# A change to a kernel

A Trainium2 kernel in raw Bass. Each change is traced through the code before it is run; then its result is given, and at the end why.

## The inputs

From the reference program:

~~~python
D_MODEL = 1024
BATCH = 1
SEQ = 256
DEPTH = 2
N_MIXERS = 2
N_META = 16
N_HEADS = 16
QK_NOPE_DIM = 64
QK_ROPE_DIM = 32
QK_HEAD_DIM = QK_NOPE_DIM + QK_ROPE_DIM
V_HEAD_DIM = 64
Q_LORA_RANK = 384
KV_LORA_RANK = 256
ROPE_THETA = 10000.0
Q_BLOCK = 128
POOL_WINDOWS = (2, 4, 8, 16)
N_POOL_GROUPS = len(POOL_WINDOWS)
POOL_GROUP_DIM = D_MODEL // N_POOL_GROUPS
D_FF = 2816
CONV_WIDTH = 3
NORM_EPS = 1e-6
N_MLA_LAYERS = len(range(0, DEPTH, N_MIXERS))
N_POOL_LAYERS = DEPTH - N_MLA_LAYERS
DEPTH_2 = 1
GLA_HEADS = 4
GLA_DK = 64
GLA_DV = 128
GLA_QK_DIM = GLA_HEADS * GLA_DK
GLA_V_DIM = GLA_HEADS * GLA_DV
GATE_RANK = 16
GATE_NORMALIZER = 16.0
CHUNK = 64
CONV_DIM = 512
IN_SPLITS = (GLA_QK_DIM, GLA_QK_DIM, GLA_V_DIM, GLA_V_DIM, GATE_RANK, CONV_DIM, CONV_DIM, CONV_DIM)
IN_DIM = sum(IN_SPLITS)
MIX_DIM = GLA_V_DIM + CONV_DIM
FFN_HIDDEN = int(math.ceil(8 * D_MODEL / 3 / 256) * 256)
PLE_DIM = 256
_drawn_inputs = setup_inputs
def setup_inputs(seed=0):
    out = dict(first_inputs(seed))
    for name, value in second_inputs(seed + 1).items():
        if name != "x":
            out[name + "_2"] = value
    return out
def setup_inputs(seed=0):
    import zlib
    import numpy as np
    out = dict(_drawn_inputs(seed))
    spreads = {}
    factors = {'ffn_conv_b': 4.541, 'b_gate_2': 7.221, 'gn_g_2': 7.096, 'ln2_g_2': 3.187, 'ln3_g_2': 8.0}
    for name, (base, spread) in spreads.items():
        noise = np.random.default_rng([zlib.crc32(name.encode()), seed]).standard_normal(out[name].shape)
        drawn = base * np.exp(spread * noise) if base else spread * noise
        out[name] = __import__('jax').numpy.asarray(drawn.astype(out[name].dtype))
    for name, factor in factors.items():
        out[name] = (out[name] * factor).astype(out[name].dtype)
    return out
~~~

## The kernel

This version passes the check below. Parts that the changes do not touch are left out, as marked.

~~~python
from contextlib import ExitStack
import numpy as np
import concourse.bass as bass
from concourse import mybir
F32 = mybir.dt.float32
F32R = mybir.dt.float32r
I32 = mybir.dt.int32
ALU = mybir.AluOpType
ACT = mybir.ActivationFunctionType
AX = mybir.AxisListType.X
LOOPED = ("e", "fpost0", "fpost1")
P = 128
D = 1024
# ... lines 14 to 19 stand in the diff
QR, KVR = 384, 256
QC, KC = QR // P, KVR // P
TQ = 96
QT = [(0, 96), (96, 96), (192, 80)]
TT = [(0, P), (P, P), (2 * P, T1 - 2 * P)]
# ... lines 25 to 27 left out
SCALE = float(NOPE + ROPE) ** -0.5
# ... lines 29 to 36 left out
NORM_BANK, R_BANK = 6, 7
# ... lines 38 to 66 left out
FIRST_UNIT, FIRST_BLOCK, UNITS, BLOCKS = {}, {}, [], []
for _name, _units, _tiles, _blocks, _eng in STREAM:
    FIRST_UNIT[_name], FIRST_BLOCK[_name] = len(UNITS), len(BLOCKS)
    for _u in range(_units):
        _n = len(UNITS)
        for _b in range(_blocks):
            BLOCKS.append(dict(unit=_n, eng=_eng, bank=(3 * (_n % 2) + _b) % 6,
                               freed=1 + sum(1 for x in BLOCKS if x["eng"] == _eng)))
        UNITS.append(dict(name=_name, u=_u, tiles=_tiles, first=len(BLOCKS) - _blocks, blocks=_blocks))
# ... lines 76 to 80 left out
class Steps:
    def __init__(self, engine, sem, marks):
        self.engine, self.sem, self.marks = engine, sem, marks
# ... lines 84 to 91 left out
    def step(self, name=None):
        self.n += 1
        if name is not None:
            self.marks[name] = (self.engine, self.n, self.label if self.i is not None else None)
        return self.sem, 1
    def now(self):
        return self.sem, self.n if self.i is None else self.i * self.stride + self.n
def program(nc, dram, marks, final):
    ctx = ExitStack()
    with ctx:
# ... lines 102 to 106 left out
        def done(name, i=None):
            engine, n, loop = marks.get(name, ("scalar", 1, None))
            stride = marks.get(("stride", engine, loop), 1)
            if final and name not in marks:
                raise KeyError(name)
            if isinstance(i, tuple):
                i, n = i[0], n - i[1] * stride
            return step_sems[engine], n if i is None else i * stride + n
        products = sem("products")
        high_parts, low_parts_v, low_parts_g = sem("high_parts"), sem("low_parts_v"), sem("low_parts_g")
        freed = {"v": sem("freed_v"), "a": sem("freed_a")}
# ... lines 118 to 123 left out
        out_written = sem("out_written")
# ... lines 125 to 129 left out
        ones = sb("ones", [P, P])
        h = sb("h", [P, DC, T1])
        m = sb("m", [P, DC, T1])
        uh = sb("u_high", [P, DC, T1], F32R)
        ul = sb("u_low", [P, DC, T1], F32R)
        acc = sb("acc", [P, 2, 3 * P])
        sq = sb("sq", [P, 2, 3 * P])
        rows = sb("r_rows", [P, T1])
        nx = sb("norm_x", [P, 8])
# ... lines 139 to 145 left out
        ur = sb("conv_in", [P, 2, 2 + T1])
        cv = sb("conv_out", [P, 2, T1])
        xf = sb("x_full", [P, T1])
        mla = ExitStack()
        Q = sb("q_heads", [96, NH, T1], stack=mla)
        K = sb("k_heads", [96, NH, T1], stack=mla)
        V = sb("v_tokens", [96, 3, D], stack=mla)
# ... lines 153 to 187 left out
        bank = [ctx.enter_context(nc.psum_tensor(f"bank{b}", [P, 512], F32)) for b in range(8)]
        def pcol(name, j=0, n=1):
            return par[:, bass.ds(PCOLS[name] + j, n)]
# ... lines 191 to 197 left out
        def _(sp):
# ... lines 199 to 207 left out
            for name, units, tiles, _, _ in STREAM:
                n0, cols, src = FIRST_UNIT[name], tiles * P, dram["w_" + name]
# ... lines 210 to 221 left out
                else:
                    with sp.Fori(0, units // 2) as i:
                        for k in range(2):
                            n = 2 * i + (n0 + k)
                            slot_free(n)
                            sp.dma_start(raw[(n0 + k) % 2][:, 0:cols], src[2 * i + k, :, :])\
                                .then_inc(loaded[(n0 + k) % 2], 16)
                if name == "down0":
                    sp.wait_ge(*done("att out 7 low"))
                    sp.dma_start(wm[:, :, :], dram["window_means"]).then_inc(tables_in, 16)
                if name == "down1":
                    sp.wait_ge(products, through(FIRST_UNIT["pool"]))
                    sp.dma_start(lmask[:, :, :], dram["lmask"]).then_inc(tables_in, 16)
                    sp.dma_start(wgu[:, :], dram["wgu"]).then_inc(tables_in, 16)
# ... lines 236 to 246 stand in the diff
            return (j, None) if j < 2 or j >= FC - 2 else (f"k{j % 2}", (j - 2) // 2)
        def up_turns(eng, S, l, turn):
            for j in range(2):
                turn(j, up_place(j), up_place(j - 1) if j else None)
            with eng.Fori(0, (FC - 4) // 2) as i:
                S.enter(f"up{l}", i)
                for k in range(2):
                    turn(2 * i + (2 + k), (f"k{k}", i), ("k0", i) if k else ("k1", (i, 1)))
                S.leave((FC - 4) // 2)
            for j in range(FC - 2, FC):
                turn(j, up_place(j), up_place(j - 1))
        @block.tensor
        def _(pe):
# ... lines 260 to 276 left out
            def unit(n, T, xs, chunk_ready=None, middle=None, i=None, order=None):
                U = UNITS[n]
# ... lines 279 to 283 left out
                for at, k in enumerate(order or range(kc)):
# ... lines 285 to 288 left out
                    for b in range(nb):
                        hi, lo = weights(n, k * nb + b)
                        last = three(bank[BLOCKS[U["first"] + b]["bank"]][:, 0:T], hi, lo,
                                     xs[0][:, k, 0:T], xs[1][:, k, 0:T], at == 0, at == kc - 1)
                        if at == kc - 1:
                            last.then_inc(products, 1)
            def blocks_in_turn(n, T, operands, kc):
                U = UNITS[n]
                parts_ready(n)
                for b in range(U["blocks"]):
                    bank_free(U["first"] + b)
                    for k in range(kc):
                        hi, lo = weights(n, k * U["blocks"] + b)
                        rhi, rlo = operands(b, k)
                        last = three(bank[BLOCKS[U["first"] + b]["bank"]][:, 0:T], hi, lo, rhi, rlo,
                                     k == 0, k == kc - 1)
# ... lines 305 to 318 stand in the diff
                for c, out in enumerate(outs):
                    last = nc.tensor.matmul(out, ones[:, :], diag[:, c * P:c * P + out.shape[1]], start=True, stop=True)
                last.then_inc(*S.step(f"{name} rows"))
            def token_rows(b, n, at=0):
                return [bank[b][:, at + i * P:at + min((i + 1) * P, n)] for i in range(-(-n // P))]
# ... lines 324 to 329 left out
            def squares(a, n):
                return [acc[:, a, i * P:(i + 1) * P] for i in range(-(-n // P))]
            def ffn_up(l, T, sums_name):
                n0 = FIRST_UNIT[f"up{l}"]
                us = (uh, ul)
                unit(n0, T, us, u_ready(sums_name))
                norm_sums(sums_name, f"{sums_name} acc {DC - 2}", squares(0, T), True)
                unit(n0 + 1, T, us, None, lambda: norm_rows(sums_name, token_rows(R_BANK, T)))
                with pe.Fori(0, (FC - 2) // 2) as i:
                    for k in range(2):
                        unit(n0 + 2 + k, T, us, i=i)
            def ffn_down(l, T):
                n0 = FIRST_UNIT[f"down{l}"]
                def x_ready(j):
                    k, i = up_place(j + 1 if l < 2 else j)
                    pe.wait_ge(*done(f"x high {l} {k}", i))
                    pe.wait_ge(*done(f"x low {l} {k}", i))
                unit(n0, T, (xh, xl), x_ready)
                unit(n0 + 1, T, (xh, xl))
                with pe.Fori(0, (DC - 2) // 2) as i:
                    for k in range(2):
                        unit(n0 + 2 + k, T, (xh, xl), i=i)
# ... lines 352 to 376 left out
            for half in range(2):
                for t, (q0, nq) in enumerate(QT):
# ... lines 379 to 381 left out
                    for k in range(KC):
# ... lines 383 to 386 left out
                        last = nc.tensor.matmul(out, ul[:, QC + k, toks], wh[n % 2][:, at],
# ... lines 388 to 392 left out
            for s in range(-1, NH + 2):
                if s + 1 < NH:
# ... lines 395 to 398 left out
                    for out, (q0, nq) in ((X[0:96, 0:96], QT[0]), (X[0:96, 96:288], QT[1]), (Y[0:80, 0:T1], QT[2])):
                        last = nc.tensor.matmul(out, Q[:, g, q0:q0 + nq], K[:, g, 0:q0 + nq], start=True, stop=True)
                    last.then_inc(*S.step(f"scores {g}"))
                if s >= 2:
# ... lines 403 to 409 left out
                    for c, (k0, nk) in enumerate(QT):
                        last = nc.tensor.matmul(o[:, k0:T1], V[0:nk, c, g * VD:(g + 1) * VD],
# ... lines 412 to 414 left out
                if 1 <= s <= NH:
# ... lines 416 to 421 left out
                    for out, t, c in ((bank[4][0:96, 0:96], 0, 0), (bank[4][0:96, 96:192], 1, 0),
# ... lines 423 to 425 left out
                        src = Pp[0:nq, g % 2, at[t] + 96 * c:at[t] + 96 * c + nk]
                        last = nc.tensor.transpose(out, src, ident[0:nq, 0:nq])
# ... lines 428 to 441 left out
            first = UNITS[n]["first"]
            parts_ready(n)
            for half in range(2):
                for t, (t0, nt_) in enumerate(TT):
                    b = first + half * len(TT) + t
                    bank_free(b)
                    for g in range(2 * half, 2 * half + 2):
                        out = bank[BLOCKS[b]["bank"]][0:nt_, (g % 2) * 256:(g % 2) * 256 + 256]
                        for k in range(2):
# ... lines 451 to 455 left out
                            last = nc.tensor.matmul(out, ul[:, 2 * g + k, toks], wh[n % 2][:, at],
                                                    start=False, stop=k == 1)
                    last.then_inc(products, 1)
# ... lines 459 to 461 left out
            for c in range(DC):
                half, g = c // 4, c // 2
                pe.wait_ge(freed["a"], BLOCKS[first + half * len(TT) + len(TT) - 1]["freed"])
                b = first + 2 * len(TT) + c
                bank_free(b)
                for t, (t0, nt_) in enumerate(TT):
                    last = nc.tensor.matmul(bank[BLOCKS[b]["bank"]][:, t0:T1], pz[0:nt_, t, c * P:(c + 1) * P],
                                            wm[0:nt_, g, WIN_AT[t]:WIN_AT[t] + T1 - t0],
                                            start=t == 0, stop=t == len(TT) - 1)
# ... lines 471 to 480 stand in the diff
                    pe.wait_ge(*done("gate inputs"))
                else:
                    pe.wait_ge(*done(f"level {l} q"))
                    pe.wait_ge(*done(f"level {l} k"))
                    pe.wait_ge(*done(f"level {LEVEL_BEFORE[l]} kept 1"))
                qs, ks = (gq, gk) if l == DIAGONAL else (ql, kl)
                for half in range(2):
                    part = slice(64 * half, 64 * half + 64)
                    for pair in range(2):
                        for i in range(2):
# ... lines 491 to 494 left out
                            last = nc.tensor.matmul(bank[6 + half][:, o:o + P],
# ... lines 496 to 507 left out
            for pair in range(2):
                last = nc.tensor.matmul(bank[6][:, pair * SEQ:(pair + 1) * SEQ], wgu[:, pair * P:(pair + 1) * P],
                                        glr[0:16, :], start=True, stop=True)
            last.then_inc(*S.step("gate logits"))
            for v in range(2):
                n = FIRST_UNIT["gin_v"] + v
                parts_ready(n)
                for t in range(2):
# ... lines 516 to 518 left out
                    for k in range(DC):
# ... lines 520 to 522 left out
                        last = nc.tensor.matmul(out, ul[:, k, toks], wh[n % 2][:, at], start=False, stop=k == DC - 1)
                    last.then_inc(products, 1)
            def gla_out():
                pe.wait_ge(*done(f"level {LEVEL_ORDER[8]} kept 1"))
                pe.wait_ge(freed["a"], BLOCKS[FIRST_BLOCK["gin_v"] + 3]["freed"])
                for head in range(GH):
# ... lines 529 to 535 left out
                    last = nc.tensor.matmul(o[:, at + P:at + 2 * P], gv[:, 1, ch],
# ... lines 537 to 578 left out
        def _(act):
            S = Steps("scalar", step_sems["scalar"], marks)
            def high(n, i=None, first=None, middle=None):
                cols, U = UNITS[n]["tiles"] * P, UNITS[n]
                at = 16 * (n // 2 + 1)
                act.wait_ge(loaded[n % 2], at if i is None else 16 * i + at)
                if n >= 2:
                    at = through(n - 2)
                    act.wait_ge(products, at if i is None else i * 2 * UNITS[n - 2]["blocks"] + at)
                split = first_half(n) if first else 0
                if first:
                    nc.scalar.activation(wh[n % 2][:, 0:split], raw[n % 2][:, 0:split], ACT.Copy).then_inc(*S.step(first))
                if middle:
                    middle()
                nc.scalar.activation(wh[n % 2][:, split:cols], raw[n % 2][:, split:cols], ACT.Copy).then_inc(high_parts, 1)
            def block_done(b, i=None, stride=0):
                act.wait_ge(products, b + 1 if i is None else i * stride + (b + 1))
            def square(name, c, src, T, sem_and_1, k=None, i=None):
                if i is not None and name != "e":
                    act.wait_ge(*done(f"{name} acc {k}", (i, 1)))
                elif i is not None:
                    pass
                elif c >= 2 and name in LOOPED:
                    act.wait_ge(*done(f"{name} acc {c % 2}", (DC - 4) // 2))
                elif c >= 2:
                    act.wait_ge(*done(f"{name} acc {c - 2}"))
                nc.scalar.activation(sq[:, (c if k is None else k) % 2, 0:T], src, ACT.Square).then_inc(*sem_and_1)
            def u_high(name, c, T, t0, gain, k=None, i=None):
                label = c if k is None else k
                if i is not None:
                    act.wait_ge(*done(f"{name} acc {k}", (i, 1)))
                nc.scalar.activation(uh[:, c, 0:T], h[:, c, t0:t0 + T], ACT.Copy, scale=pcol(gain, c))\
# ... lines 611 to 617 stand in the diff
                    block_done(b, i, stride)
                    nc.scalar.activation(sq[:, c % 2, 0:T1], src, ACT.Square, scale=scale)\
# ... lines 620 to 629 stand in the diff
                    act.wait_ge(*done(f"x full {l} {k}", i))
                    nc.scalar.activation(xh[:, j, 0:T], xf[:, 0:T], ACT.Copy).then_inc(*S.step(f"x high {l} {k}"))
                def turn(j, place, before):
                    k, i = place
                    n = n0 + (j if i is None else 2 + int(k[1]))
                    U = UNITS[n]
                    high(n + 2, i, f"first high {l} {k}", middle=None if conv else lambda: silu(n, i, k))
                    if conv:
                        if before is not None:
                            act.wait_ge(*done(f"x full {l} {k}", i))
# ... lines 640 to 646 stand in the diff
                        if before is not None:
                            x_high(place, j - 1)
                        act.wait_ge(*done(f"taps {l} 0 {k}", i))
                        nc.scalar.activation(cv[:, 0, 0:T], cv[:, 0, 0:T], ACT.Silu).then_inc(*S.step(f"silu {l} {k}"))
                    else:
                        x_high(place, j)
                def silu(n, i, k):
                    B = BLOCKS[UNITS[n]["first"]]
                    act.wait_ge(freed["v"], B["freed"] if i is None else 4 * i + B["freed"])
                    nc.scalar.activation(cv[:, 0, 0:T], ur[:, 0, 2:2 + T], ACT.Silu).then_inc(*S.step(f"silu {l} {k}"))
                nc.scalar.activation(warm[:, :], ident[:, 0:1], ACT.Silu).then_inc(*S.step())
                up_turns(act, S, l, turn)
                if conv:
                    x_high(up_place(FC), FC - 1)
            def ffn_down(l):
                n0, b0 = FIRST_UNIT[f"down{l}"], FIRST_BLOCK[f"down{l}"]
                with act.Fori(0, (DC - 2) // 2) as i:
                    S.enter(f"down{l}", i)
                    for k in range(2):
                        post(f"fpost{l}", 2 * i + k, n0 + k, b0 + k, f"ffn_post{l}", k, i, 2)
                        high(n0 + k + 2, i)
                    S.leave((DC - 2) // 2)
                for c in range(DC - 2, DC):
                    post(f"fpost{l}", c, n0 + c, b0 + c, f"ffn_post{l}")
                    high(n0 + c + 2)
# ... lines 672 to 704 left out
            def heads_out(name, dst):
                for b in range(8):
                    block_done(FIRST_BLOCK[name] + b)
                    src = bank[BLOCKS[FIRST_BLOCK[name] + b]["bank"]]
# ... lines 709 to 716 left out
            for s in range(NH + 4):
# ... lines 718 to 726 left out
                if s < NH:
                    act.wait_ge(*done(f"neg max {s}"))
                    X, Y = bank[s % 2], bank[2 + s % 2]
                    for t, src in enumerate((X[0:96, 0:96], X[0:96, 96:288], Y[0:80, 0:T1])):
                        nq, at, w = QT[t][1], (0, 96, 288)[t], src.shape[1]
                        step = S.step(f"exp {s}")
                        nc.scalar.activation(Pp[0:nq, s % 2, at:at + w], src, ACT.Exp, bias=nb[0:nq, s % 2, t:t + 1],
                                             scale=SCALE, accum_out=sm[0:nq, s % 2, t:t + 1]).then_inc(*step)
# ... lines 735 to 753 left out
            for half in range(2):
                for t, (t0, nt_) in enumerate(TT):
                    b = FIRST_BLOCK["pool"] + half * len(TT) + t
                    block_done(b)
                    nc.scalar.activation(pz[0:nt_, t, half * 512:(half + 1) * 512], bank[BLOCKS[b]["bank"]][0:nt_, :],
                                         ACT.Copy, scale=nr[0:nt_, t:t + 1]).then_inc(freed["a"], 1)
            act.wait_ge(*done("pool gains"))
            n = FIRST_UNIT["pool"]
            for b in range(8):
                post("post1", b, n, FIRST_BLOCK["pool"] + 2 * len(TT) + b, psg[:, b:b + 1], scale=pcol("pool_scale", b))
# ... lines 764 to 771 stand in the diff
                act.wait_ge(*done(f"g h {c}"))
                u_high("g", c, T, META, "ln1")
            n = FIRST_UNIT["gin_a"]
            high(n + 2)
# ... lines 776 to 778 left out
            act.wait_ge(*S.now())
# ... lines 780 to 818 left out
            for pair in range(2):
                src = bank[6 + pair][:, :]
# ... lines 821 to 845 left out
            for b in range(8):
                block_done(FIRST_BLOCK["pproj"] + b)
                nc.scalar.activation(m[:, b, 0:T], bank[BLOCKS[FIRST_BLOCK["pproj"] + b]["bank"]][:, 0:T], ACT.Copy)\
                    .then_inc(freed["a"], 1)
            high(FIRST_UNIT["pproj"] + 2)
            ffn_up(2, T, False)
            n0, b0 = FIRST_UNIT["down2"], FIRST_BLOCK["down2"]
            with act.Fori(0, (DC - 2) // 2) as i:
                S.enter("down2", i)
                for k in range(2):
                    high(n0 + k + 2, i)
                    act.wait_ge(freed["v"], 2 * i + BLOCKS[b0 + k]["freed"])
                    u_high("e", 2 * i + k, T, META, "ln3", k, i)
                S.leave((DC - 2) // 2)
            for c in range(DC - 2, DC):
                high(n0 + c + 2)
                act.wait_ge(freed["v"], BLOCKS[b0 + c]["freed"])
# ... lines 863 to 874 stand in the diff
        @block.vector
        def _(dve):
            S = Steps("vector", step_sems["vector"], marks)
            def low(n, i=None, first=None, middle=None):
                cols, split = vector_cols(n), 0
                if first:
                    split = first_half(n)
                    dve.wait_ge(*done(first, i))
                    nc.vector.tensor_tensor(wl[n % 2][:, 0:split], raw[n % 2][:, 0:split],
                                            wh[n % 2][:, 0:split].bitcast(F32), ALU.subtract).then_inc(*S.step())
                if middle:
                    middle()
                dve.wait_ge(high_parts, n + 1 if i is None else 2 * i + (n + 1))
                nc.vector.tensor_tensor(wl[n % 2][:, split:cols], raw[n % 2][:, split:cols],
                                        wh[n % 2][:, split:cols].bitcast(F32), ALU.subtract).then_inc(low_parts_v, 1)
            def block_done(b, i=None, stride=0):
                dve.wait_ge(products, b + 1 if i is None else i * stride + (b + 1))
            def u_low(name, c, T, t0, gain, k=None, i=None):
                label = c if k is None else k
                dve.wait_ge(*done(f"{name} u high {label}", i))
                nc.vector.scalar_tensor_tensor(ul[:, c, 0:T], h[:, c, t0:t0 + T], pcol(gain, c),
                                               uh[:, c, 0:T].bitcast(F32), ALU.mult, ALU.subtract)\
# ... lines 897 to 907 stand in the diff
                nc.vector.tensor_scalar(ax, x, GUESS_A * GUESS_A, None, ALU.mult).then_inc(*S.step())
                dve.wait_ge(*S.now())
                nc.vector.tensor_scalar(y.bitcast(I32), t.bitcast(I32), -1.0, float(GUESS), ALU.mult, ALU.add)\
                    .then_inc(*S.step())
                def times_y(by):
                    dve.wait_ge(*S.now())
                    nc.vector.tensor_tensor(t, y, y, ALU.mult).then_inc(*S.step())
                    dve.wait_ge(*S.now())
                    nc.vector.tensor_tensor(t, t, by, ALU.mult).then_inc(*S.step())
                    dve.wait_ge(*S.now())
                times_y(x)
                nc.vector.scalar_tensor_tensor(y, t, -GUESS_B, y, ALU.add, ALU.mult).then_inc(*S.step())
                times_y(ax)
                nc.vector.scalar_tensor_tensor(t, t, -10.0 / 3.0, t, ALU.add, ALU.mult).then_inc(*S.step())
                dve.wait_ge(*S.now())
                nc.vector.scalar_tensor_tensor(y, t, 5.0, y, ALU.add, ALU.mult).then_inc(*S.step())
                dve.wait_ge(*S.now())
                if name in ("a1", "g"):
                    nc.vector.tensor_scalar(nr[:, 0:n], y, -GUESS_A * 3.0 / 8.0, None, ALU.mult)\
                        .then_inc(*S.step(f"{name} 1/rms"))
                if name == "a1":
                    return
                for c in range(n):
                    step = S.step(f"{name} diagonal")
                    nc.vector.tensor_scalar(diag[:, c * P:(c + 1) * P], ident[:, :], ny[:, c:c + 1],
                                            -GUESS_A * 3.0 / 8.0, ALU.mult, ALU.mult).then_inc(*step)
            def one(T, a=0):
                return [(a, a + -(-T // P), 1.0 / D)]
            def keep_rows(name, T):
                dve.wait_ge(*done(f"{name} rows"))
                nc.vector.tensor_copy(rows[:, 0:T], bank[R_BANK][:, 0:T]).then_inc(*S.step())
                dve.wait_ge(*S.now())
            def scaled(out, b, sem_and_1, T, i=None, stride=0):
                block_done(b, i, stride)
                nc.vector.tensor_tensor(out, bank[BLOCKS[b]["bank"]][:, 0:T], rows[:, 0:T], ALU.mult)\
                    .then_inc(*sem_and_1)
# ... lines 944 to 965 stand in the diff
                    dve.wait_ge(*S.now())
                    value = cv[:, 1, 0:T] if conv else ur[:, 1, 2:2 + T]
                    nc.vector.tensor_tensor(xf[:, 0:T], cv[:, 0, 0:T], value, ALU.mult)\
                        .then_inc(*S.step(f"x full {l} {k}"))
# ... lines 970 to 972 left out
                    nc.vector.tensor_tensor(xl[:, j, 0:T], xf[:, 0:T], xh[:, j, 0:T].bitcast(F32), ALU.subtract)\
                        .then_inc(*S.step(f"x low {l} {k}"))
                def turn(j, place, before):
                    k, i = place
# ... lines 977 to 984 stand in the diff
                        low(n + 2, i, f"first high {l} {k}")
                        for tap in (1, 0):
                            for hf in range(2):
                                if tap == 1:
                                    dve.wait_ge(*done(f"tap 2 {l} {hf} {k}", i))
# ... lines 990 to 996 stand in the diff
                    else:
                        def full():
                            freed_wait(b + 1, i)
                            x_full(place, place)
                        low(n + 2, i, f"first high {l} {k}", full)
                        x_low(place, j)
                up_turns(dve, S, l, turn)
                if conv:
                    x_full(up_place(FC), up_place(FC - 1))
                    x_low(up_place(FC), FC - 1)
            def ffn_down_lows(l):
                n0 = FIRST_UNIT[f"down{l}"]
                with dve.Fori(0, (DC - 2) // 2) as i:
                    for k in range(2):
                        low(n0 + k + 2, i)
                low(n0 + DC)
            nc.vector.memset(ones[:, :], 1.0).then_inc(*S.step())
            nc.vector.memset(ur[:, :, :], 0.0).then_inc(*S.step())
            nc.vector.memset(mx[:, :, :], 0.0).then_inc(*S.step())
            nc.vector.memset(sm[:, :, :], 1.0).then_inc(*S.step())
            nc.vector.memset(sq[:, :, :], 0.0).then_inc(*S.step())
# ... lines 1018 to 1054 left out
                nc.vector.tensor_tensor(dst[:, :], bank[BLOCKS[b + hf]["bank"]][:, 0:T1], ropeR[:, hf, :], ALU.mult)\
# ... lines 1056 to 1066 left out
                    nc.vector.tensor_tensor(dst[:, :], bank[BLOCKS[b + hf]["bank"]][:, 0:T1], rope[:, hf, :], ALU.mult)\
# ... lines 1068 to 1080 left out
                    nc.vector.tensor_copy(V[0:nq, t, half * 512:(half + 1) * 512], bank[BLOCKS[b]["bank"]][0:nq, :])\
                        .then_inc(freed["v"], 1)
            for s in range(NH + 4):
# ... lines 1084 to 1107 left out
                if 1 <= s <= NH:
# ... lines 1109 to 1112 left out
                    for t, w in enumerate((96, 192, T1)):
                        nq, at = QT[t][1], (0, 96, 288)[t]
                        step = S.step(f"probs {g}")
                        nc.vector.tensor_scalar(Pp[0:nq, p, at:at + w], Pp[0:nq, p, at:at + w], rc[0:nq, p, t:t + 1],
                                                None, ALU.mult).then_inc(*step)
# ... lines 1118 to 1121 left out
                                            ALU.subtract).then_inc(*S.step(f"att out {pair} low"))
            for u in range(3):
                low(FIRST_UNIT["wo"] + u + 2)
            add_post("post0", "f0", "ffn_pre0", T1, 0, FIRST_UNIT["wo"] + 5)
            ffn_up(0, T1, True, "f0")
# ... lines 1127 to 1134 stand in the diff
            norm("g", one(T))
            keep_rows("g", T)
            n, b = FIRST_UNIT["gin_a"], FIRST_BLOCK["gin_a"]
            scaled(glr[:, :], b, (freed["v"], 1), T)
            for pair in range(2):
                block_done(b + 1 + pair)
                nc.vector.scalar_tensor_tensor(gq[:, pair * T:(pair + 1) * T], bank[BLOCKS[b + 1 + pair]["bank"]][:, 0:T],
                                               float(GDK) ** -0.5, rows[:, 0:T], ALU.mult, ALU.mult)\
                    .then_inc(freed["v"], 1)
# ... lines 1144 to 1247 left out
                        nc.vector.scalar_tensor_tensor(o, o, pcol("gn"), m[:, head, 0:T], ALU.mult, ALU.mult)\
# ... lines 1249 to 1267 left out
                nc.vector.tensor_tensor(h[:, c, META:T1], h[:, c, META:T1], bank[BLOCKS[b]["bank"]][:, 0:T], ALU.add)\
# ... lines 1269 to 1282 left out
            n0, b0 = FIRST_UNIT["down2"], FIRST_BLOCK["down2"]
            with dve.Fori(0, (DC - 2) // 2) as i:
                S.enter("down2", i)
                for k in range(2):
                    add_block(2 * i + k, b0 + k, i, 2)
                    low(n0 + k + 2, i)
                    u_low("e", 2 * i + k, T, META, "ln3", k, i)
                S.leave((DC - 2) // 2)
            for c in range(DC - 2, DC):
                add_block(c, b0 + c)
# ... lines 1293 to 1304 stand in the diff
                    dve.wait_ge(*done(f"ple gate {c}"))
                    nc.vector.tensor_tensor(cv[:, b, 0:T], cv[:, b, 0:T], m[:, c, 0:T], ALU.mult).then_inc(*S.step())
                    dve.wait_ge(*S.now())
                    nc.vector.tensor_tensor(h[:, c, META:T1], h[:, c, META:T1], cv[:, b, 0:T], ALU.add)\
                        .then_inc(*S.step(f"out h {c}"))
                dve.wait_ge(*S.now())
            norm("out", one(T))
            dve.wait_ge(*done("out rows"))
            for c in range(DC):
                nc.vector.scalar_tensor_tensor(m[:, c, 0:T], h[:, c, META:T1], pcol("lnf", c), bank[R_BANK][:, 0:T],
                                               ALU.mult, ALU.mult).then_inc(*S.step(f"final {c}"))
        @block.gpsimd
        def _(pool):
            S = Steps("pool", step_sems["pool"], marks)
            def low(n, i=None):
                at = slice(vector_cols(n), UNITS[n]["tiles"] * P)
                pool.wait_ge(high_parts, n + 1 if i is None else 2 * i + (n + 1))
                nc.gpsimd.tensor_tensor(wl[n % 2][:, at], raw[n % 2][:, at], wh[n % 2][:, at].bitcast(F32),
                                        ALU.subtract).then_inc(low_parts_g, 1)
            def clear(after, T=T1):
                pool.wait_ge(*done(f"{after} sums"))
                nc.gpsimd.memset(acc[:, 0, 0:T], 0.0).then_inc(*S.step())
            def add_square(name, c, T, ready, a=0, k=None):
                label = c if k is None else k
                pool.wait_ge(*ready)
                pool.wait_ge(*S.now())
                step = S.step(f"{name} acc {label}")
                nc.gpsimd.tensor_tensor(acc[:, a, 0:T], acc[:, a, 0:T], sq[:, label % 2, 0:T], ALU.add).then_inc(*step)
            def up_lows(l):
                n0 = FIRST_UNIT[f"up{l}"]
                with pool.Fori(0, (FC - 2) // 2) as i:
                    for k in range(2):
# ... lines 1337 to 1353 stand in the diff
                add_square("a0", c, T1, done(f"a0 sq {c}"))
            low(0)
            low(1)
            clear("a0")
            low(2)
            for j in range(QC + KC):
                pool.wait_ge(*done(f"latent sq {j}"))
                pool.wait_ge(*S.now())
                step = S.step("kv squares" if j == QC + KC - 1 else f"latent acc {j}")
                a = 0 if j < QC else 1
                nc.gpsimd.tensor_tensor(acc[:, a, 0:T1], acc[:, a, 0:T1], sq[:, j % 2, 0:T1], ALU.add).then_inc(*step)
# ... lines 1365 to 1367 left out
            for u in range(4):
                for c in range(2 * u, min(2 * u + 2, DC - 1)):
                    add_square("post0", c, T1, done(f"post0 sq {c}"))
                low(FIRST_UNIT["wo"] + u + 2)
            clear("post0")
            for c in range(DC - 1):
# ... lines 1374 to 1380 stand in the diff
            clear("a1")
            for b in range(DC - 1):
                add_square("post1", b, T1, done(f"post1 sq {b}"))
# ... lines 1384 to 1393 stand in the diff
                add_square("g", c, T, done(f"g sq {c}"))
            for n in range(FIRST_UNIT["gin_a"] + 2, FIRST_UNIT["gin_c"] + 6):
                low(n)
            clear("g")
            for u in range(4):
                low(FIRST_UNIT["wout"] + u + 2)
                for c in range(2 * u, min(2 * u + 2, DC - 1)):
                    add_square("f2", c, T, done(f"f2 sq {c}"))
# ... lines 1402 to 1404 left out
            n0 = FIRST_UNIT["down2"]
# ... lines 1406 to 1425 left out
def _layout(x):
# ... lines 1427 to 1452 left out
    for l, up, down in ((0, f("ffn_w_up")[0], f("ffn_w_down")[0]), (1, f("ffn_w_up")[1], f("ffn_w_down")[1]),
                        (2, f("w_gate_upffn_2")[0], f("w_down_2")[0])):
# ... lines 1455 to 1462 left out
    conv = [np.r_[o[6] + j * P:o[6] + (j + 1) * P, o[7] + j * P:o[7] + (j + 1) * P, o[5] + j * P:o[5] + (j + 1) * P]
# ... lines 1464 to 1473 left out
    par.update(q_norm=f("mla_q_norm")[0], kv_norm=f("mla_kv_norm")[0], pool_scale=f("pool_scale")[0],
               ln1=f("ln1_g_2")[0], ln2=f("ln2_g_2")[0], ln3=f("ln3_g_2")[0], lnf=f("lnf_g_2"),
               b_gate=f("b_gate_2")[0], conv2=f("conv_w_2")[0], gn=f("gn_g_2")[0])
# ... lines 1477 to 1490 left out
        for i, (t0, n) in enumerate(TT):
# ... lines 1492 to 1503 left out
    for final in (False, True):
        nc = bacc.Bacc("TRN2", target_bir_lowering=False, num_devices=1)
        dram = {name: nc.dram_tensor(f"{name}_dram", a.shape, mybir.dt.from_np(a.dtype), kind="ExternalInput").ap()
                for name, a in arrays.items()}
# ... lines 1508 to 1512 left out
~~~

## The check

Each version is built for the chip and then run in the instruction-level simulator with its race detector on. The run must end, and the outputs must be finite and agree with the reference within bounds. A version can fail by a data race, a semaphore race, a deadlock, NaN or inf, wrong values, a read of memory that it has not written, or a refusal by the build. The simulator fills memory that was never written with NaN and refuses most reads of bytes that still belong to an earlier tile. The race detector takes semaphore waits and drains, with what follows from them, as order. Queue order serves between TensorE's matmuls and transposes, except in the row-tile case below; on another engine it does not order a compute instruction's write after an earlier compute instruction's read, whatever the distance. It also counts as data races, when nothing orders them, two engines on one PSUM bank and 32-partition quadrant, reads included; two matmuls from different row tiles of one tiling mode into one bank and quadrant; and two Pool instructions in which different Q7 cores both read or both write the same 16 partitions, the cores being counted from each operand's start partition. A wait on an engine's compute instruction covers its earlier compute instructions. Most reads of SBUF or PSUM bytes last written under another tensor's name are refused, padding included.

## Change 1, to the kernel above

~~~diff
--- before.py
+++ after.py
@@ -14,6 +14,7 @@
 DC = D // P
 META, SEQ = 16, 256
 T1 = META + SEQ
+HISTORY = 2
 FF = 2816
 FC = FF // P
 NH, NOPE, ROPE, VD = 16, 64, 32, 64
@@ -236,11 +237,10 @@
                 if name == "wout":
                     sp.wait_ge(*done("conv y low 3"))
                     sp.dma_start(cv[:, :, 0:SEQ], dram["p_t"]).then_inc(p_in, 16)
-            for c in range(2):
-                sp.wait_ge(*done(f"final {4 * c + 3}"))
-                sp.dma_start(dram["out"][:, 4 * c:4 * c + 4, :], m[:, 4 * c:4 * c + 4, 0:SEQ])\
-                    .then_inc(out_written, 16)
-            sp.wait_ge(out_written, 32)
+            for c in range(0, DC, 2):
+                sp.wait_ge(*done(f"final {c + 1}"))
+                sp.dma_start(dram["out"][:, c:c + 2, :], m[:, c:c + 2, 0:SEQ]).then_inc(out_written, 16)
+            sp.wait_ge(out_written, 16 * DC // 2)
         def first_half(n):
             return vector_cols(n) // P // 2 * P
         def up_place(j):
@@ -305,14 +305,14 @@
                     last.then_inc(products, 1)
             def norm_sums(name, after, squares, last_chunk=False):
                 pe.wait_ge(*done(after))
+                for c, x in enumerate(squares):
+                    last = nc.tensor.matmul(bank[NORM_BANK][:, c:c + 1], x, ones[:, 0:1], start=True, stop=True)
                 if last_chunk:
+                    last.then_inc(*S.step(f"{name} first sums"))
                     pe.wait_ge(*done(f"{name} sq {DC - 1}"))
-                for c, x in enumerate(squares):
-                    out = bank[NORM_BANK][:, c:c + 1]
-                    last = nc.tensor.matmul(out, x, ones[:, 0:1], start=True, stop=not last_chunk)
-                    if last_chunk:
-                        x = sq[:, (DC - 1) % 2, c * P:(c + 1) * P]
-                        last = nc.tensor.matmul(out, x, ones[:, 0:1], start=False, stop=True)
+                    for c in range(len(squares)):
+                        last = nc.tensor.matmul(bank[NORM_BANK][:, 8 + c:9 + c], sq[:, (DC - 1) % 2, c * P:(c + 1) * P],
+                                                ones[:, 0:1], start=True, stop=True)
                 last.then_inc(*S.step(f"{name} sums"))
             def norm_rows(name, outs):
                 pe.wait_ge(*done(f"{name} diagonal"))
@@ -471,10 +471,10 @@
                 last.then_inc(products, 1)
             norm_sums("post1", f"post1 acc {DC - 2}", squares(0, T1), True)
             norm_rows("post1", token_rows(R_BANK, T1))
-            ffn_up(1, T1, "f1")
-            ffn_down(1, T1)
-            norm_sums("fpost1", f"fpost1 acc {DC - 2}", squares(0, T1), True)
-            norm_rows("fpost1", token_rows(R_BANK, T1))
+            ffn_up(1, SEQ + HISTORY, "f1")
+            ffn_down(1, SEQ)
+            norm_sums("fpost1", f"fpost1 acc {DC - 2}", squares(0, SEQ), True)
+            norm_rows("fpost1", token_rows(R_BANK, SEQ))
             def level(l):
                 if l == DIAGONAL:
                     pe.wait_ge(freed["v"], BLOCKS[FIRST_BLOCK["gin_k"] + 1]["freed"])
@@ -611,7 +611,8 @@
                     .then_inc(*S.step(f"{name} u high {label}"))
                 square(name, c, h[:, c, t0:t0 + T], T, S.step(f"{name} sq {label}"), k, i)
             def post(name, c, n, b, gain, k=None, i=None, stride=0, scale=None):
-                src = bank[BLOCKS[b]["bank"]][:, 0:T1]
+                T = SEQ if name == "fpost1" else T1
+                src = bank[BLOCKS[b]["bank"]][:, 0:T]
                 if scale is not None:
                     if c >= 2:
                         act.wait_ge(*done(f"{name} acc {c - 2}"))
@@ -620,10 +621,10 @@
                         .then_inc(*S.step(f"{name} sq {c}"))
                 else:
                     block_done(b, i, stride)
-                    square(name, c, src, T1, S.step(f"{name} sq {c if k is None else k}"), k, i)
-                nc.scalar.activation(m[:, c, :], src, ACT.Copy,
+                    square(name, c, src, T, S.step(f"{name} sq {c if k is None else k}"), k, i)
+                nc.scalar.activation(m[:, c, 0:T], src, ACT.Copy,
                                      scale=gain if scale is not None else pcol(gain, c)).then_inc(freed["a"], 1)
-            def ffn_up(l, T, conv):
+            def ffn_up(l, T, conv, skip=0):
                 n0, b0 = FIRST_UNIT[f"up{l}"], FIRST_BLOCK[f"up{l}"]
                 def x_high(turn_, j):
                     k, i = turn_
@@ -640,7 +641,7 @@
                         for hf in range(2):
                             B = BLOCKS[U["first"] + hf]
                             act.wait_ge(freed["v"], B["freed"] if i is None else 4 * i + B["freed"])
-                            nc.scalar.activation(cv[:, hf, 0:T], ur[:, hf, 2:2 + T], ACT.Identity,
+                            nc.scalar.activation(cv[:, hf, 0:T], ur[:, hf, 2 + skip:2 + skip + T], ACT.Identity,
                                                  bias=pcol(f"cb{l}", hf * FC + j),
                                                  scale=pcol(f"cw{l}", (2 * 2 + hf) * FC + j))\
                                 .then_inc(*S.step(f"tap 2 {l} {hf} {k}"))
@@ -764,8 +765,8 @@
             high(n + 2)
             for c in range(DC):
                 act.wait_ge(*done(f"f1 h {c}"))
-                u_high("f1", c, T1, 0, "ffn_pre1")
-            ffn_up(1, T1, True)
+                u_high("f1", c, SEQ + HISTORY, META - HISTORY, "ffn_pre1")
+            ffn_up(1, SEQ, True, HISTORY)
             ffn_down(1)
             T = SEQ
             for c in range(DC):
@@ -863,12 +864,12 @@
                 u_high("e", c, T, META, "ln3")
             for u in range(4):
                 n = FIRST_UNIT["pgate"] + u
+                if n + 2 < len(UNITS):
+                    high(n + 2)
                 for b in range(2):
                     c = 2 * u + b
                     act.wait_ge(freed["v"], BLOCKS[FIRST_BLOCK["pgate"] + c]["freed"])
                     nc.scalar.activation(cv[:, b, 0:T], cv[:, b, 0:T], ACT.Sigmoid).then_inc(*S.step(f"ple gate {c}"))
-                if n + 2 < len(UNITS):
-                    high(n + 2)
                 for c in range(2 * u, 2 * u + 2):
                     act.wait_ge(*done(f"out h {c}"))
                     square("out", c, h[:, c, META:T1], T, S.step(f"out sq {c}"))
@@ -897,11 +898,17 @@
                     .then_inc(*S.step(f"{name} u low {label}"))
             def norm(name, slices):
                 n = slices[-1][1]
-                dve.wait_ge(*done(f"{name} sums"))
+                parts = name not in ("c", "gn")
+                dve.wait_ge(*done(f"{name} first sums" if parts else f"{name} sums"))
                 for c0, c1, inv in slices:
                     nc.vector.tensor_scalar(nx[:, c0:c1], bank[NORM_BANK][:, c0:c1], inv, EPS, ALU.mult, ALU.add)\
                         .then_inc(*S.step())
                 dve.wait_ge(*S.now())
+                if parts:
+                    dve.wait_ge(*done(f"{name} sums"))
+                    nc.vector.scalar_tensor_tensor(nx[:, 0:n], bank[NORM_BANK][:, 8:8 + n], slices[0][2], nx[:, 0:n],
+                                                   ALU.mult, ALU.add).then_inc(*S.step())
+                    dve.wait_ge(*S.now())
                 x, ax, t, y = nx[:, 0:n], nh[:, 0:n], nt[:, 0:n], ny[:, 0:n]
                 nc.vector.tensor_scalar(t.bitcast(I32), x.bitcast(I32), 1, None, ALU.arith_shift_right)\
                     .then_inc(*S.step())
@@ -944,22 +951,23 @@
             def freed_wait(b, i=None):
                 dve.wait_ge(freed["v"], BLOCKS[b]["freed"] if i is None else 4 * i + BLOCKS[b]["freed"])
             def add_post(name, nxt, gain, T, t0, unit):
-                norm(name, one(T1))
+                Tm = SEQ if name == "fpost1" else T1
+                norm(name, one(Tm))
                 low(unit)
                 dve.wait_ge(*done(f"{name} rows"))
                 for c in range(DC + 1):
                     if c < DC:
-                        nc.vector.tensor_tensor(m[:, c, :], m[:, c, :], bank[R_BANK][:, 0:T1], ALU.mult)\
+                        nc.vector.tensor_tensor(m[:, c, 0:Tm], m[:, c, 0:Tm], bank[R_BANK][:, 0:Tm], ALU.mult)\
                             .then_inc(*S.step())
                         dve.wait_ge(*S.now())
-                        nc.vector.tensor_tensor(h[:, c, :], h[:, c, :], m[:, c, :], ALU.add)\
+                        nc.vector.tensor_tensor(h[:, c, T1 - Tm:T1], h[:, c, T1 - Tm:T1], m[:, c, 0:Tm], ALU.add)\
                             .then_inc(*S.step(f"{nxt} h {c}"))
                     if c >= 1:
                         u_low(nxt, c - 1, T, t0, gain)
-            def ffn_up(l, T, conv, name):
-                n0 = FIRST_UNIT[f"up{l}"]
-                norm(name, one(T))
-                keep_rows(name, T)
+            def ffn_up(l, T, conv, name, skip=0):
+                n0, T_in = FIRST_UNIT[f"up{l}"], T + skip
+                norm(name, one(T_in))
+                keep_rows(name, T_in)
                 def x_full(place, of):
                     k, i = place
                     dve.wait_ge(*done(f"silu {l} {of[0]}", of[1]))
@@ -977,8 +985,8 @@
                     n = n0 + (j if i is None else 2 + int(k[1]))
                     b = UNITS[n]["first"]
                     dve.wait_ge(*S.now())
-                    scaled(ur[:, 0, 2:2 + T], b, (freed["v"], 1), T, i, 4)
-                    scaled(ur[:, 1, 2:2 + T], b + 1, (freed["v"], 1), T, i, 4)
+                    scaled(ur[:, 0, 2:2 + T_in], b, (freed["v"], 1), T_in, i, 4)
+                    scaled(ur[:, 1, 2:2 + T_in], b + 1, (freed["v"], 1), T_in, i, 4)
                     if conv:
                         if before is not None:
                             x_full(place, before)
@@ -990,7 +998,7 @@
                                 elif hf == 0:
                                     dve.wait_ge(*S.now())
                                 nc.vector.scalar_tensor_tensor(
-                                    cv[:, hf, 0:T], ur[:, hf, tap:tap + T], pcol(f"cw{l}", (tap * 2 + hf) * FC + j),
+                                    cv[:, hf, 0:T], ur[:, hf, skip + tap:skip + tap + T], pcol(f"cw{l}", (tap * 2 + hf) * FC + j),
                                     cv[:, hf, 0:T], ALU.mult, ALU.add).then_inc(*S.step(f"taps {l} {hf} {k}"))
                         if before is not None:
                             x_low(place, j - 1)
@@ -1127,8 +1135,8 @@
             ffn_down_lows(0)
             add_post("fpost0", "a1", "mix_pre1", T1, 0, FIRST_UNIT["down0"] + DC + 1)
             norm("a1", one(T1))
-            add_post("post1", "f1", "ffn_pre1", T1, 0, FIRST_UNIT["pool"] + 2)
-            ffn_up(1, T1, True, "f1")
+            add_post("post1", "f1", "ffn_pre1", SEQ + HISTORY, META - HISTORY, FIRST_UNIT["pool"] + 2)
+            ffn_up(1, SEQ, True, "f1", HISTORY)
             ffn_down_lows(1)
             T = SEQ
             add_post("fpost1", "g", "ln1", T, META, FIRST_UNIT["down1"] + DC + 1)
@@ -1293,12 +1301,13 @@
                 low(n0 + c + 2)
                 u_low("e", c, T, META, "ln3")
             norm("e", one(T))
+            low(FIRST_UNIT["pgate"] + 2)
             keep_rows("e", T)
             for u in range(4):
                 n = FIRST_UNIT["pgate"] + u
                 for b in range(2):
                     scaled(cv[:, b, 0:T], FIRST_BLOCK["pgate"] + 2 * u + b, (freed["v"], 1), T)
-                if n + 2 < len(UNITS):
+                if u == 1:
                     low(n + 2)
                 for b in range(2):
                     c = 2 * u + b
@@ -1337,17 +1346,17 @@
                         low(n0 + k + 2, i)
                 for j in range(FC - 2, FC):
                     low(n0 + j + 2)
-            def down(l):
+            def down(l, T):
                 n0, b0, name = FIRST_UNIT[f"down{l}"], FIRST_BLOCK[f"down{l}"], f"fpost{l}"
                 with pool.Fori(0, (DC - 2) // 2) as i:
                     S.enter(f"down{l}", i)
                     for k in range(2):
-                        add_square(name, 2 * i + k, T1, done(f"{name} sq {k}", i), k=k)
+                        add_square(name, 2 * i + k, T, done(f"{name} sq {k}", i), k=k)
                         low(n0 + k + 2, i)
                     S.leave((DC - 2) // 2)
                 for c in range(DC - 2, DC):
                     if c < DC - 1:
-                        add_square(name, c, T1, done(f"{name} sq {c}"))
+                        add_square(name, c, T, done(f"{name} sq {c}"))
                     low(n0 + c + 2)
             pool.wait_ge(*done("constants"))
             for c in range(DC - 1):
@@ -1374,7 +1383,7 @@
                 add_square("f0", c, T1, done(f"f0 sq {c}"))
             up_lows(0)
             clear("f0")
-            down(0)
+            down(0, T1)
             clear("fpost0")
             for c in range(DC - 1):
                 add_square("a1", c, T1, done(f"a1 sq {c}"))
@@ -1384,10 +1393,10 @@
             low(FIRST_UNIT["pool"] + 2)
             clear("post1")
             for c in range(DC - 1):
-                add_square("f1", c, T1, done(f"f1 sq {c}"))
+                add_square("f1", c, SEQ + HISTORY, done(f"f1 sq {c}"))
             up_lows(1)
             clear("f1")
-            down(1)
+            down(1, SEQ)
             T = SEQ
             clear("fpost1")
             for c in range(DC - 1):
~~~

### Trace

1. The hunks in order.
- `HISTORY = 2` is a new constant.
- The output goes out in four DMAs of two chunks each; `out_written` is waited at `16 * DC // 2`.
- `norm_sums`: sums of `acc` go to columns 0.. of `bank[NORM_BANK]`, with a new mark `first sums`. Sums of the last `sq` go to columns 8.. of the same bank.
- PE, layer 1: `ffn_up(1, 258)`, `ffn_down(1, 256)`, and `fpost1` sums and rows over 256.
- ACT `post`: width T is 256 for `fpost1`. `ffn_up` gains `skip`, so tap 2 reads `ur` shifted. `u_high("f1")` covers 258 columns from 14.
- ACT `pgate`: `high(n + 2)` moves ahead of the sigmoids.
- DVE `norm`: `parts` reads bank 6 after `first sums`, then reads columns 8.. after `sums`.
- DVE `add_post`, `ffn_up`, taps: width and offset changes.
- DVE `pgate`: `low` for unit +2 moves ahead of `keep_rows`, and the later one is issued only at u == 1.
- Pool: `down(l, T)`, and the f1 squares over 258.

2. Output DMAs. The loop runs c = 0, 2, 4, 6, waiting on `final 1`, `final 3`, `final 5`, `final 7`. Four DMAs of 16 give 64, and `16 * 8 // 2` is 64. The only wait on `out_written` takes the full sum, so intermediate counts cannot mislead it. Each `m[:, c:c + 2, 0:SEQ]` was finished by the vector instruction waited for and its earlier ones. Closed.

3. Conv shift in layer 1. `u_high` reads `h[:, c, 14:272]`, so input column i is token 14 + i. `scaled` writes `ur[:, hf, 2:260]`. Output i is token 16 + i, which is input column i + 2, at `ur[4 + i]`. Tap 2 reads `ur[2 + skip:...]` = `ur[4:260]`, tap 1 reads `ur[3:259]`, and tap 0 reads `ur[2:258]`. All lie inside the written 2..260, and the two history tokens replace zero padding correctly. The right tokens meet the right taps.

4. Widths after it. `xf`, `xh`, `xl` take T = 256, and `ffn_down(1, SEQ)` reads 256. `post` writes `m[:, c, 0:256]`, and `add_post` multiplies by 256 row columns and adds into `h[:, c, 16:272]`. `g` reads from META with 256. The consumers need only tokens from META on. Consistent.

5. Square sums with 258 tokens. `squares(0, 258)` has three slices, up to column 384. Pool adds `sq[..., 0:258]` over `acc` after `clear("post1")` zeroed 0..272. Columns 258..271 of `sq` may hold older squares. They reach only the padding tokens of the third column, since each output partition is one token, and `token_rows(R_BANK, 258)` uses just two columns of the third block. `sq` is memset at the start; the initialisation of the end of `acc` is in left-out lines. No effect on used tokens follows from the change.

6. `pgate` reorder. ACT at u = 0 issues `high(pgate + 2)`, which waits for products through unit `pgate`. DVE has done all `u_low("e")` and `norm("e")` before `low(pgate + 2)`. The ACT instruction needs nothing that DVE issues later if PE runs unit `pgate` before it takes the rows; that PE order is left out. Count of lows: one before the loop for +2 and one at u = 1 for +3, the same two as before, since the old condition passed only for units that exist. No cycle shows in the printed lines.

7. Norm operands. `nx` is `[P, 8]` and n is at most 3 for a 272-token norm, so columns 8..10 do not overlap columns 0..2. The `scalar_tensor_tensor` has one PSUM tensor input and one SBUF input, which the Trainium skill's PSUM page allows. Each matmul has start and stop set, so clearing the bank's `has_written` bits by a later matmul leaves the data of columns 0..2 intact. Value: (acc/D + EPS) + sq/D, correct.

8. Now the order in bank 6. Can PE write columns 8.. while DVE reads columns 0..? PE: the last first-sum matmul does `last.then_inc(*S.step(f"{name} first sums"))`. Then `pe.wait_ge(*done(f"{name} sq {DC - 1}"))`, then matmuls into `bank[NORM_BANK][:, 8 + c:9 + c]`. DVE: `dve.wait_ge(*done(f"{name} first sums"...))`, then `tensor_scalar(nx[:, c0:c1], bank[NORM_BANK][:, c0:c1], ...)`. The read is thus released before the second matmuls, and its completion is signalled only by `S.step()`, which PE does not wait for before those matmuls.

9. Could the wait for `sq 7` carry the order indirectly? Take f1. On ACT, `u_high` for c = 7 waits for `f1 h 7`, and its square waits for `f1 acc 5`. On DVE, `f1 h 7` comes in `add_post`, before `ffn_up` calls `norm("f1")`. So `sq 7` depends on DVE instructions ahead of the read, never on the read. Take post1: `sq 7` waits for products and `post1 acc 5`, again nothing from `norm`. For fpost1 the chain is the same. No edge joins the DVE read to the second PE group, in either direction.

10. Do disjoint columns excuse it? Both touch bank 6 on all 128 partitions: `ones[:, 0:1]` with a 128-column stationary operand fills four quadrants, and DVE reads them all. The Trainium skill's PSUM page states that a TensorE write and a VectorE read on the same bank and quadrant collide even at disjoint columns, and the check counts such a pair as a data race. The old code made DVE wait for `sums`, after all matmuls of the group; that cover is gone for the first read.

11. Weighing. Steps 2 to 7 leave no fault in the printed lines. Steps 8 to 10 leave an unordered pair in bank 6, present for every norm with `parts`, from the first such norm on, on every schedule as far as order goes. The detector judges by waits, so timing would not hide it. The values would be right if the accesses happened apart. The forecast is a data race on the PSUM bank, reported at the first split norm.

Verdict before the run: it fails with a data race (chance of passing: 5 in 100).

### Result

The version failed with a data race.

~~~text
PsumBankConflict: PSUM bank conflict (core 0): DVE READ(bank6) and the earlier PE WRITE(bank6) both use PSUM bank 6, partitions 0-31, and nothing orders them: the earlier instruction is PE instruction #78 and engine DVE is only synchronized with PE instructions through #75.
Prior Instruction I-500 :  PE Matmult out=[dt.float32@bank6_set+10:[[512, 128], [1, 1]]] in=[dt.float32@ones_set:[[128, 128], [1, 1]], dt.float32@sq_set+640:[[768, 128], [1, 128]]] start_tensor_calc=True stop_tensor_calc=True tile_size=(128, 128) tile_position=(0, 0)  update:S[tensor_steps]++1
Current Instruction I-6190 : DVE TensorScalarPtr wait:S[tensor_steps]>=1 out=[dt.float32@norm_x_set:[[8, 128], [1, 3]]] in=[dt.float32@bank6_set:[[512, 128], [1, 3]], 0.0009765625, 0.000001] op0=AluOpType.mult reverse0=False op1=AluOpType.add reverse1=False apply_transpose=False is_tensor_scalar_addr=False is_scalar_tensor_tensor=False is_tensor_tensor_scan=False negate_second_output=False  update:S[vector_steps]++1
~~~

## Trying a fix

Step 8 found this: PE #78, writing `bank6_set+10` from `sq`, is a second-group matmul, while DVE, synchronized through #75, reads columns 0 to 2 into `norm_x`. PE must wait for that read before the second group; this keeps the split and the early read.

~~~diff
--- before.py
+++ after.py
@@ -311,4 +311,5 @@
                     last.then_inc(*S.step(f"{name} first sums"))
                     pe.wait_ge(*done(f"{name} sq {DC - 1}"))
+                    pe.wait_ge(*done(f"{name} means"))
                     for c in range(len(squares)):
                         last = nc.tensor.matmul(bank[NORM_BANK][:, 8 + c:9 + c], sq[:, (DC - 1) % 2, c * P:(c + 1) * P],
@@ -903,5 +904,5 @@
                 for c0, c1, inv in slices:
                     nc.vector.tensor_scalar(nx[:, c0:c1], bank[NORM_BANK][:, c0:c1], inv, EPS, ALU.mult, ALU.add)\
-                        .then_inc(*S.step())
+                        .then_inc(*S.step(f"{name} means"))
                 dve.wait_ge(*S.now())
                 if parts:
~~~

PE waits for the named DVE read before touching columns 8 onward, and DVE reads those only after `sums`, so both pairs in bank 6 are ordered. Step counts stay the same. The new risk is a cycle, should DVE wait before `norm` for PE work issued after the sums; the printed call sites show none, though the one for `a0` is left out. A hidden second fault is possible but looks unlikely. Chance of passing: 85 in 100.

The patched version passed the check.

The pass confirms that the missing edge was from the DVE read to the second group of matmuls, and that the added wait closes no cycle; the patched version was not run on a chip. It cures the fault. The split and the early read stay; given up is the freedom to run the second group beside that read. The mark `means` is also set for `c` and `gn`, harmlessly. The vector engine's call for `f2` and most of the tensor engine's call sites are left out as well as the one for `a0`, so that no cycle arises there rests on the passing run.

## Why change 1 failed

The rule that decides is the check's: two engines on one PSUM bank and 32-partition quadrant must be ordered, reads included. The Trainium skill's PSUM page says the same of disjoint columns. Before the change, the DVE wait for `done(f"{name} sums")` stood ahead of the read and covered every matmul of the norm.

A chip could be harmed: the PSUM page reports that such an overlap raises `PSUM_COLLISION` and gives readers wrong data. Whether these two would overlap in time was not tested on a chip.

The trace in hindsight. The forecast was right. Step 8 decided it by showing the DVE read released before the second matmuls, and step 10 excluded disjoint columns as an excuse. Step 9 tested f1, post1 and fpost1, whereas the message's wait for `tensor_steps>=1` likely points to the first norm, whose lines are left out; the same missing edge was reported there. Step 6 left the PE order around `pgate` open and step 5 left the initial fill of `acc`. The failing run settled neither; the patched version touches neither and passed, so neither made the check fail. Step 11's "every norm with `parts`" rests on calls partly left out.

To carry over. When a reduction into one PSUM bank is split so that another engine may read the first part early, check that a wait orders that read against the later matmuls into the same bank and quadrant; other columns there give no protection.
